# A change to a kernel

A Trainium2 kernel in raw Bass. Each change is traced through the code before it is run; then its result is given, and at the end why.

## The inputs

From the reference program:

~~~python
D_MODEL = 1024
BATCH = 1
SEQ = 512
DEPTH = 1
DEC_BATCH = 1
DEC_SEQ = 64
PAST_LEN = 256
CHUNK = 64
GLA_HEADS = 4
GLA_DK = 64
GLA_DV = 128
GLA_LOWRANK = 16
GLA_TAU = 16.0
GLA_BLOCK = 16
ATT_HEADS = 8
ATT_KV_HEADS = 2
ATT_HD = 64
IDX_HEADS = 4
IDX_DIM = 64
TOPK_MAX = 256
D_FF = 2816
EPS = 1e-6
GLA_QK = GLA_HEADS * GLA_DK
GLA_V = GLA_HEADS * GLA_DV
ATT_Q = ATT_HEADS * ATT_HD
ATT_KV = ATT_KV_HEADS * ATT_HD
MIX_WIDTH = GLA_V + ATT_Q
IN_WIDTH = 2 * GLA_QK + GLA_V + GLA_LOWRANK + GLA_V + ATT_Q + 2 * ATT_KV + IDX_HEADS * IDX_DIM + IDX_DIM + IDX_HEADS
kernel_name = 'hybrid_gla_dsa_macaron_stream_step'
_drawn_inputs = setup_inputs
def setup_inputs(seed: int = 0) -> dict:
    key = jax.random.key(seed)
    ks = iter(jax.random.split(key, 40))
    f32 = jnp.float32
    def nrm(shape, scale):
        return jax.random.normal(next(ks), shape, f32) * scale
    def gain(shape):
        return 1.0 + 0.02 * jax.random.normal(next(ks), shape, f32)
    D = D_MODEL
    return {
        'x_prompt': nrm((BATCH, SEQ, D), 1.0),
        'x_sample': nrm((DEC_BATCH, DEC_SEQ, D), 1.0),
        'c_prompt': nrm((BATCH, D), 1.0),
        'c_sample': nrm((DEC_BATCH, D), 1.0),
        'cache_k': nrm((DEPTH, DEC_BATCH, PAST_LEN, ATT_KV_HEADS, ATT_HD), 1.0),
        'cache_v': nrm((DEPTH, DEC_BATCH, PAST_LEN, ATT_KV_HEADS, ATT_HD), 1.0),
        'cache_idx_k': nrm((DEPTH, DEC_BATCH, PAST_LEN, IDX_DIM), 1.0),
        'state_gla': nrm((DEPTH, DEC_BATCH, GLA_HEADS, GLA_DK, GLA_DV), 0.5),
        'w_ada': nrm((DEPTH, D, 9 * D), 0.5 * D ** -0.5),
        'b_ada': nrm((DEPTH, 9 * D), 0.02),
        'g_ffn1': gain((DEPTH, D)),
        'w1_gate': nrm((DEPTH, D, D_FF), D ** -0.5),
        'w1_up': nrm((DEPTH, D, D_FF), D ** -0.5),
        'w1_down': nrm((DEPTH, D_FF, D), D_FF ** -0.5),
        'g_mix': gain((DEPTH, D)),
        'w_in': nrm((DEPTH, D, IN_WIDTH), D ** -0.5),
        'w_a2': nrm((DEPTH, GLA_LOWRANK, GLA_QK), GLA_LOWRANK ** -0.5),
        'b_a': nrm((DEPTH, GLA_QK), 0.1),
        'g_gla': gain((DEPTH, GLA_DV)),
        'g_q': gain((DEPTH, ATT_HD)),
        'g_k': gain((DEPTH, ATT_HD)),
        'w_out': nrm((DEPTH, MIX_WIDTH, D), MIX_WIDTH ** -0.5),
        'g_ffn2': gain((DEPTH, D)),
        'w2_gate': nrm((DEPTH, D, D_FF), D ** -0.5),
        'w2_up': nrm((DEPTH, D, D_FF), D ** -0.5),
        'w2_down': nrm((DEPTH, D_FF, D), D_FF ** -0.5),
        'g_out': gain((DEPTH, D)),
    }
def setup_inputs(seed=0):
    import zlib
    import numpy as np
    out = dict(_drawn_inputs(seed))
    spreads = {}
    factors = {'cache_k': 23.844,
     'state_gla': 3.783,
     'g_ffn1': 8.0,
     'g_gla': 179.603,
     'g_q': 200.0,
     'g_k': 25.048,
     'g_ffn2': 22.531,
     'g_out': 21.742,
     'cache_v': 8.0,
     'cache_idx_k': 6.005}
    for name, (base, spread) in spreads.items():
        noise = np.random.default_rng([zlib.crc32(name.encode()), seed]).standard_normal(out[name].shape)
        drawn = base * np.exp(spread * noise) if base else spread * noise
        out[name] = __import__('jax').numpy.asarray(drawn.astype(out[name].dtype))
    for name, factor in factors.items():
        out[name] = (out[name] * factor).astype(out[name].dtype)
    return out
~~~

## The kernel

This version passes the check below. Parts that the changes do not touch are left out, as marked.

~~~python
from contextlib import ExitStack
import numpy as np
import concourse.bass as bass
from concourse import mybir
ALU = mybir.AluOpType
ACT = mybir.ActivationFunctionType
F32 = mybir.dt.float32
F32R = mybir.dt.float32r
I32 = mybir.dt.int32
P = 128
D = 1024
KD = D // P
DFF = 2816
NF = DFF // P
NPROMPT = 512
NSAMPLE = 64
T = NPROMPT + NSAMPLE
HALF = T // 2
PAST = 256
LSAMPLE = PAST + NSAMPLE
CREDIT = 2
LAG = 4
SPARE = 2
GLA_HEADS, GLA_DK, GLA_DV, LOWRANK, GBLOCK = 4, 64, 128, 16, 16
TAU = 16.0
HEADS, KV_HEADS, HD = 8, 2, 64
PER_KV = HEADS // KV_HEADS
IDX_HEADS = 4
EPS = 1e-6
TOPK_PROMPT = min(256, NPROMPT // 4)
TOPK_SAMPLE = min(256, LSAMPLE // 4)
INADMISSIBLE = -3.0e38
TAKEN = -3.4e38
DROPPED = -1.0e30
IQ, IK, GA, AK, AV, AQ, GR, GQ, GK, GV = 0, 2, 3, 4, 5, 6, 10, 14, 16, 18
NZ = 22
BESIDE = (9 * KD - 2 * KD) // 2
MIXER_LOADS = 16 * 7
DOWN_PARTS = ((0, 6), (6, 5), (11, 6), (17, 5))
TILES = [(P * i, P, P * (i + 1), TOPK_PROMPT // 8) for i in range(4)] + [(NPROMPT, NSAMPLE, LSAMPLE, TOPK_SAMPLE // 8)]
SAMPLE = 4
ATTENTION_ORDER = (0, SAMPLE, 1, 2, 3)
CONST_AT = {}
# ... lines 44 to 46 left out
NCONST = sum(w for _, w in CONST_AT.values())
FAR = 1.0e30
FARTHEST = 3.4e38
def program(nc, I, O):
    with ExitStack() as ctx:
# ... lines 52 to 116 left out
        after = at[0]
# ... lines 118 to 124 left out
        v_tok = place("v_tok", [P, 2, 4 * GLA_DV])
        k_tok = place("k_tok", [P, 2 * P])
        k_block = place("k_block", [P, 8, 2 * P])
        attn = place("attn", [P, 2, GLA_HEADS, P])
        assert at[0] <= g_at
        k_dec = place("k_dec", [P, 2, T], F32, offset=cond_at)
# ... lines 131 to 134 left out
        def c(name, rows=P):
            a, w = CONST_AT[name]
            return const[0:rows, a:a + w]
        ident = c("ident")
# ... lines 139 to 145 left out
        acc = ctx.enter_context(nc.psum_tensor("acc", [P, 4, 512], F32))
        aux = ctx.enter_context(nc.psum_tensor("aux", [P, 4, 512], F32))
        def sem(name):
            return ctx.enter_context(nc.semaphore(name))
        def accumulator(b):
            return acc[:, 2 * b:2 * b + 2, 0:HALF]
# ... lines 152 to 159 left out
        def halves(ap):
            return ap.rearrange("p (a n) -> p a n", a=2)
# ... lines 162 to 182 left out
        qk_sq, qk_ss, qk_rms, qk_rstd, qk_wide, qk_ready, keys_joined = (
            sem(n) for n in ("qk_sq", "qk_ss", "qk_rms", "qk_rstd", "qk_wide", "qk_ready", "keys_joined"))
        v_turned, v_ready = sem("v_turned"), sem("v_ready")
        tok_made, tok_ready, block_ready, attn_made, attn_ready, u_made, s_ready, inter_made, o_ready, s_first = (
            sem(n) for n in ("tok_made", "tok_ready", "block_ready", "attn_made", "attn_ready", "u_made",
                             "s_ready", "inter_made", "o_ready", "s_first"))
        o_within, attn_zero, q_zero, q_apart = sem("o_within"), sem("attn_zero"), sem("q_zero"), sem("q_apart")
        gla_sq, gla_ss, gla_rms, gla_rstd, gla_wide, gla_scaled, gla_done = (
# ... lines 191 to 196 left out
        Y_POOL, Y_VECTOR = (1, 3, 6), (0, 2, 4, 5, 7)
# ... lines 198 to 200 left out
        SLOTS = len(TILES) * HEADS
        STEPS = T // GBLOCK
        PAIRS = SLOTS // 2
        BESIDE_Z = 12
        FIRST_UNIT = 14
        MIX_ORDER = (4, 5, 6, 7, 0, 1, 2, 3)
        def gla_steps(p):
            first = 10 + 5 * min(p - BESIDE_Z - 1, 2) + 4 * max(p - BESIDE_Z - 3, 0)
            if p == BESIDE_Z:
                return list(range(10))
            return list(range(first, first + (5 if p < BESIDE_Z + 3 else 4))) if p < PAIRS else []
        def pair_of(unit, quarter):
            place_in_order = 4 * (unit - FIRST_UNIT) + quarter - 4
            return (place_in_order // 2, place_in_order % 2) if place_in_order >= 0 else (-1, place_in_order % 2)
# ... lines 215 to 218 left out
        def state_slot(n):
            return (n + n // (NPROMPT // GBLOCK)) % 9
        def first_free(n):
            return n - 7 + n // (NPROMPT // GBLOCK)
# ... lines 223 to 304 left out
        def _(pool):
# ... lines 306 to 341 left out
            paired(Z0 + NZ, 2)
            pool.wait_ge(z_ready, NZ + SPARE)
            pool.wait_ge(split, WOUT + 2 + CREDIT)
            pool.memset(attn[:, :, :, :], 0.0).then_inc(attn_zero, 1)
            pool.wait_ge(attn_zero, 1)
            pool.wait_ge(mixer_in, MIXER_LOADS)
            for i, (t0, nt, _, _) in enumerate(TILES):
                for half in range(nt // (4 * GBLOCK)):
                    blocks = slice(4 * half, 4 * half + 4)
                    pool.wait_ge(tok_ready, i + 1)
                    if i:
                        pool.wait_ge(u_made, 8 * i - 4 + 4 * half)
                    pool.tensor_tensor(
                        k_block[0:nt, blocks, :],
                        k_tok[0:nt, :].rearrange("p (o n) -> p o n", o=1).to_broadcast([nt, 4, 2 * P]),
                        c("block", nt)[:, blocks].rearrange("p (n o) -> p n o", o=1).to_broadcast([nt, 4, 2 * P]),
                        ALU.mult).then_inc(block_ready, 1)
            paired(WOUT + 2, KD)
            ahead(FFN2, DOWN2, 0)
            pool.wait_ge(rstd_ready, 8)
            for n, k in enumerate(Y_POOL):
                pool.wait_ge(y_gained, n + 1)
                pool.tensor_tensor(y[:, k, :], y[:, k, :], rstd[:, :], ALU.mult).then_inc(y_pool_ready, 1)
        @block.scalar
        def _(act):
# ... lines 367 to 444 left out
            def z_pair(i):
                for j in range(2):
                    round_unit(i * 16 + (8 * Z0 + 32), i * 2 + (Z0 + 2 + j), j)
                    act.wait_ge(used, i * 2 + (Z0 + j + 1 + CREDIT))
                    act.activation(halves(z[:, bass.ds(i * 2 + j, 1), :].rearrange("p o n -> p (o n)")), accumulator(j),
                                   ACT.Copy).then_inc(z_ready, 1)
# ... lines 451 to 494 left out
            def exponential(m):
                g, kv, r = m // HEADS, m % 2, m // 2 % PER_KV
                _, nq, nk, _ = TILES[tile_of(m // 2)]
                act.wait_ge(s_biased, m + 1)
                if g >= 2 and m % HEADS == 0:
                    act.wait_ge(inverse_ready, g - 1)
                head = PER_KV * kv + r
                act.activation(prob(m)[0:nq, 0:nk], prob(m)[0:nq, 0:nk], ACT.Exp, scale=-1.0,
                               bias=least[0:nq, m % 4:m % 4 + 1],
                               accum_out=sums[0:nq, g % 2, head:head + 1]).then_inc(p_exp, 1)
            def turned(m):
                _, nq, nk, _ = TILES[tile_of(m // 2)]
                act.wait_ge(pT_made, m + 1)
                if m >= 4:
                    act.wait_ge(pv_made, m // 2 - 1)
                full, rest = nk // P, nk % P
                src = aux[:, 3, :].rearrange("p (n q) -> p n q", n=4)
                if rest:
                    act.activation(probs_t[0:rest, m % 4, full, 0:nq], src[0:rest, full, 0:nq], ACT.Copy)
                act.activation(probs_t[:, m % 4, 0:full, 0:nq], src[:, 0:full, 0:nq], ACT.Copy).then_inc(pT_ready, 1)
# ... lines 515 to 521 left out
            def pair_begun(p):
                if turned_group(p) is not None:
                    inverse_copied(turned_group(p))
                if 2 <= p < PAIRS + 2:
                    turned(2 * p - 3)
                if p < PAIRS:
                    exponential(2 * p)
            def pair_ended(p):
                if 1 <= p < PAIRS + 1:
                    turned(2 * p - 2)
                if p < PAIRS:
                    exponential(2 * p + 1)
            def between(u, q):
                if (u, q) == (4, 0):
                    index_weights()
                m = 8 * (u - 4) + 2 * q - 2
                if 0 <= m < 4 * IDX_HEADS:
                    positive_logits(m)
                    positive_logits(m + 1)
                if (u, q) == (6, 3):
                    log_decay()
                if (u, q) == (8, 2):
                    values_by_token()
                if (u, q) == (10, 0):
                    decay_factors()
                if (u, q) == (11, 2):
                    qk_root()
                if (u, q) == (19, 3):
                    queries_apart()
                p, half = pair_of(u, q)
                if 0 <= p < BESIDE_Z:
                    if half == 0:
                        pair_begun(p)
                    else:
                        pair_ended(p)
                if p == BESIDE_Z:
                    turned(2 * p - 3 + half)
            with act.Fori(0, 2) as i:
                z_pair(i)
            for u in range(4, NZ):
# ... lines 562 to 565 left out
                act.activation(halves(z[:, u, :]), accumulator(u % 2),
                               ACT.Silu if GR <= u < GR + 4 else ACT.Copy).then_inc(z_ready, 1)
                between(u, 3)
            def turned_tile(i):
                _, nt, _, _ = TILES[i]
                act.wait_ge(tok_made, i + 1)
                if i >= 2:
                    act.wait_ge(inter_made, 8 * (i - 1))
                if i:
                    act.wait_ge(block_ready, 2 * i)
                act.activation(v_tok[0:nt, i % 2, :], acc[0:nt, 0, :], ACT.Copy)
                act.activation(k_tok[0:nt, :], acc[0:nt, 1, 0:2 * P], ACT.Copy).then_inc(tok_ready, 1)
            def gla_out(i):
                t0, nt, _, _ = TILES[i]
                act.wait_ge(inter_made, min(8 * (i + 1), STEPS))
                act.activation(z[:, GV:GV + 4, t0:t0 + nt], acc[:, 2, :].rearrange("p (h n) -> p h n", h=4)[:, :, 0:nt],
                               ACT.Copy).then_inc(o_ready, 1)
            def gla_step(n):
                i, b = n // 8, n % 8
                if b == 2 and 1 <= i <= SAMPLE:
                    gla_out(i - 1)
                if b == 4 and i < SAMPLE:
                    turned_tile(i + 1)
                if n == STEPS + 2:
                    gla_out(SAMPLE)
                if (b == 6 and i) or n == STEPS + 3:
                    gla_root(i - 1 if n < STEPS + 3 else SAMPLE)
            def gla_root(t):
                t0, nt, _, _ = TILES[t]
                sums_of = acc[0:4, 1, 2 * P:2 * P + nt] if t < SAMPLE else aux[0:4, 0, 0:nt]
                act.wait_ge(gla_ss, t + 1)
                act.activation(rstd[0:4, t0:t0 + nt], sums_of, ACT.Sqrt, bias=eps[0:4, :], scale=1.0 / GLA_DV).then_inc(gla_rms, 1)
            turned_tile(0)
            for p in range(BESIDE_Z, PAIRS + 2):
                steps_here = gla_steps(p)
                if p == BESIDE_Z:
                    for n in steps_here[0:6]:
                        gla_step(n)
                    exponential(2 * p)
                    exponential(2 * p + 1)
                    for n in steps_here[6:]:
                        gla_step(n)
                else:
                    for q in range(4):
                        if q == 0:
                            pair_begun(p)
                        if q == 2:
                            pair_ended(p)
                        for n in steps_here[q:q + 1] + (steps_here[4:5] if q == 3 else []):
                            gla_step(n)
            act.wait_ge(att_ready, len(TILES))
            for k in range(4, KD):
                act.activation(h_hi[:, k, :], z[:, AQ + k - 4, :], ACT.Copy).then_inc(mix_rounded, 1)
            act.wait_ge(gla_done, len(TILES))
            for k in range(GLA_HEADS):
                act.activation(h_hi[:, k, :], z[:, GV + k, :], ACT.Copy).then_inc(mix_rounded, 1)
            with act.Fori(0, KD // 2) as i:
                for s in range(2):
# ... lines 624 to 631 left out
        def _(pe):
# ... lines 633 to 719 left out
            def z_pair(i):
                for j in range(2):
                    pe.wait_ge(z_ready, i * 2 + (j - 1 + SPARE))
                    product(i * 2 + (Z0 + j), j, j, h_hi, h_lo, range(KD))
# ... lines 724 to 772 left out
            def pair_scores(p):
                ti, r = tile_of(p), p % PER_KV
                t0, nq, nk, _ = TILES[ti]
                if p:
                    pe.wait_ge(s_biased, 2 * p)
                else:
                    pe.wait_ge(qk_ready, 5)
                if ti == SAMPLE and r == 0:
                    pe.wait_ge(keys_joined, 1)
                for kv in range(KV_HEADS):
                    rows = slice(HD * kv, HD * kv + HD)
                    keys = kT_sample[rows, :] if ti == SAMPLE else z[rows, AK, 0:nk]
                    pe.matmul(aux[0:nq, kv, 0:nk], z[rows, AQ + r, t0:t0 + nq], keys, start=True, stop=True).then_inc(s_made, 1)
            def turn(m):
                _, nq, nk, _ = TILES[tile_of(m // 2)]
                pe.wait_ge(p_exp, m + 1)
                if m:
                    pe.wait_ge(pT_ready, m)
                if m >= HEADS - 1:
                    pe.wait_ge(inverse_kept, (m + 1) // HEADS)
                for n in range(-(-nk // P)):
                    w = min(P, nk - P * n)
                    ins = pe.transpose(aux[0:w, 3, P * n:P * n + nq], prob(m)[0:nq, P * n:P * n + w], ident[0:nq, 0:nq])
                ins.then_inc(pT_made, 1)
            def weigh(p):
                ti, r = tile_of(p), p % PER_KV
                _, nq, nk, _ = TILES[ti]
                v = v_sample if ti == SAMPLE else v_prompt
                pe.wait_ge(pT_ready, 2 * p + 2)
                if r == 0 and p:
                    pe.wait_ge(att_ready, p // PER_KV)
                last = -(-nk // P) - 1
                for n in range(last + 1):
                    w = min(P, nk - P * n)
                    for kv in range(KV_HEADS):
                        rows = slice(HD * kv, HD * kv + HD)
                        ins = pe.matmul(aux[rows, 2, P * r:P * r + nq], v[0:w, n, rows], probs_t[0:w, (2 * p + kv) % 4, n, 0:nq],
                                        start=(n == 0), stop=(n == last), skip_group_check=True)
                ins.then_inc(pv_made, 1)
# ... lines 812 to 819 left out
            def pair_begun(p):
                if turned_group(p) is not None:
                    turn_inverse(turned_group(p))
                if 2 <= p < PAIRS + 2:
                    turn(2 * p - 3)
            def pair_ended(p):
                if 2 <= p < PAIRS + 2:
                    weigh(p - 2)
                if 1 <= p < PAIRS + 1:
                    turn(2 * p - 2)
                if p + 1 < PAIRS:
                    pair_scores(p + 1)
            def between(u, q):
                if (u, q) == (4, 0):
                    index_weights()
                m = 8 * (u - 4) + 2 * q - 2
                if 0 <= m < 4 * IDX_HEADS:
                    logits(m)
                    logits(m + 1)
                if u == 6 and q >= 2:
                    decay_inputs(q - 2)
                if (u, q) == (8, 2):
                    values_by_token()
                if (u, q) == (11, 2):
                    qk_sums()
                j = 4 * (u - 13) + q
                if 0 <= j < 5:
                    qk_spread_out(j)
                p, half = pair_of(u, q)
                if p < 0 and (u, q) == (FIRST_UNIT, 3):
                    pair_scores(0)
                if 0 <= p < BESIDE_Z:
                    if half == 0:
                        pair_begun(p)
                    else:
                        pair_ended(p)
                if p == BESIDE_Z:
                    if half == 0:
                        turn(2 * p - 3)
                    else:
                        weigh(p - 2)
                        turn(2 * p - 2)
            for u in range(4, NZ):
                pe.wait_ge(z_ready, u - 1 + SPARE)
                pe.wait_ge(split, Z0 + u + 1 + CREDIT)
# ... lines 865 to 871 left out
                    if q == 3:
                        ins.then_inc(used, 1)
                    between(u, q)
            def turn_tile(i):
                t0, nt, _, _ = TILES[i]
                if i:
                    pe.wait_ge(attn_ready, i)
                if i >= 3:
                    pe.wait_ge(gla_scaled, i - 2)
                for h in range(GLA_HEADS):
                    pe.transpose(acc[0:nt, 0, P * h:P * h + P], z[:, GV + h, t0:t0 + nt], ident)
                for j in range(2):
                    ins = pe.transpose(acc[0:nt, 1, P * j:P * j + P], z[:, GK + j, t0:t0 + nt], ident)
                ins.then_inc(tok_made, 1)
            def tile_scores(i):
                t0, nt, _, _ = TILES[i]
                pe.wait_ge(tok_ready, i + 1)
                for h in range(GLA_HEADS):
                    rows = slice(GLA_DK * (h % 2), GLA_DK * (h % 2) + GLA_DK)
                    ins = pe.matmul(acc[0:nt, h % 2, P * (h // 2):P * (h // 2) + nt], k_dec[rows, h // 2, t0:t0 + nt],
                                    z[rows, GQ + h // 2, t0:t0 + nt], start=True, stop=True)
                ins.then_inc(attn_made, 1)
            def addition(n):
                i, b = n // 8, n % 8
                _, nt, _, _ = TILES[i]
                pe.wait_ge(block_ready, 2 * i + b // 4 + 1)
                if n:
                    pe.wait_ge(s_ready, n)
                for h in range(GLA_HEADS):
                    rows = slice(GLA_DK * (h % 2), GLA_DK * (h % 2) + GLA_DK)
                    ins = pe.matmul(acc[rows, 3, P * (h // 2):P * (h // 2) + P], k_block[0:nt, b, GLA_DK * h:GLA_DK * (h + 1)],
                                    v_tok[0:nt, i % 2, P * h:P * h + P], start=True, stop=True)
                ins.then_inc(u_made, 1)
            def within(i):
                _, nt, _, _ = TILES[i]
                pe.wait_ge(attn_ready, i + 1)
                if i:
                    pe.wait_ge(o_ready, i)
                for h in range(GLA_HEADS):
                    at_h = P * h
                    ins = pe.matmul(acc[:, 2, at_h:at_h + nt], v_tok[0:nt, i % 2, P * h:P * h + P],
                                    attn[0:nt, i % 2, h, 0:nt], start=(h == 0), stop=False, skip_group_check=True)
                if nt < P:
                    ins.then_inc(o_within, 1)
                    pe.wait_ge(o_within, 1)
            def from_state(n):
                i, b = n // 8, n % 8
                t0 = TILES[i][0] + GBLOCK * b
                if n % (NPROMPT // GBLOCK) == 0:
                    pe.wait_ge(s_first, 1 + n // (NPROMPT // GBLOCK))
                else:
                    pe.wait_ge(s_ready, n)
                pe.wait_ge(q_zero, 2)
                pe.wait_ge(q_apart, 2)
                for j in range(2):
                    out = acc[:, 2, 2 * P * j:2 * P * (j + 1)].rearrange("p (r t) -> p r t", r=2)[:, :, GBLOCK * b:GBLOCK * (b + 1)]
                    ins = pe.matmul(out, state[:, j, state_slot(n), :], q_half[:, j, :, t0:t0 + GBLOCK],
                                    start=False, stop=(j == 1 and (b == 7 or n == STEPS - 1)), skip_group_check=True)
                ins.then_inc(inter_made, 1)
            def gla_addition(n):
                if n < STEPS:
                    addition(n)
            def tile_mean_square(i):
                t0, nt, _, _ = TILES[i]
                pe.wait_ge(gla_sq, i + 1)
                if i == SAMPLE:
                    pe.wait_ge(s_biased, SLOTS)
                elif i + 2 < len(TILES):
                    pe.wait_ge(tok_ready, i + 3)
                else:
                    pe.wait_ge(attn_ready, len(TILES))
                sums_of = acc[0:4, 1, 2 * P:2 * P + nt] if i < SAMPLE else aux[0:4, 0, 0:nt]
                for h in range(GLA_HEADS):
                    ins = pe.matmul(sums_of, gla_sum[:, h, :], q_half[:, h // 2, h % 2, t0:t0 + nt],
                                    start=(h == 0), stop=(h == GLA_HEADS - 1))
                ins.then_inc(gla_ss, 1)
            def gla_spread_out(i):
                t0, nt, _, _ = TILES[i]
                pe.wait_ge(gla_rstd, i + 1)
                if i < 3:
                    pe.wait_ge(attn_ready, i + 3)
                    out = acc[:, 0, :]
                else:
# ... lines 955 to 959 left out
            def gla_step(n):
                i, b = n // 8, n % 8
                if b == 2 and n < STEPS:
                    within(i)
                if 2 <= n < STEPS + 2:
                    from_state(n - 2)
                if b == 3 and i < SAMPLE:
                    turn_tile(i + 1)
                if (b == 5 and i) or n == STEPS + 3:
                    tile_mean_square(i - 1 if n < STEPS + 3 else SAMPLE)
                if b == 1 and i >= 2 and n < STEPS:
                    gla_spread_out(i - 2)
                if b == 7 and i < SAMPLE:
                    if i:
                        pe.wait_ge(gla_rms, i)
                    tile_scores(i + 1)
            pe.wait_ge(gla_in_ready, 2)
            pe.wait_ge(z_ready, NZ + SPARE)
            turn_tile(0)
            tile_scores(0)
            for p in range(BESIDE_Z, PAIRS + 2):
                steps_here = gla_steps(p)
                if p == BESIDE_Z:
                    for n in steps_here:
                        gla_addition(n)
                        gla_step(n)
                        if n == 6:
                            pair_scores(p + 1)
                else:
                    for q in range(4):
                        if q == 0:
                            pair_begun(p)
                        if q == 1:
                            weigh(p - 2)
                        if q == 2 and p < PAIRS + 1:
                            turn(2 * p - 2)
                        if q == 3 and p + 1 < PAIRS:
                            pair_scores(p + 1)
                        for n in steps_here[q:q + 1] + (steps_here[4:5] if q == 3 else []):
                            gla_addition(n)
                            gla_step(n)
                if p == PAIRS:
                    gla_spread_out(3)
            gla_spread_out(SAMPLE)
            pe.wait_ge(gla_scaled, 3)
            pe.wait_ge(gla_rms, 4)
            pe.wait_ge(attn_ready, len(TILES))
            pe.wait_ge(o_ready, len(TILES))
            pe.wait_ge(s_ready, STEPS)
            product_pair(WOUT, mix_ready, 0, MIX_ORDER)
            with pe.Fori(1, KD // 2) as i:
# ... lines 1011 to 1016 left out
        def _(vec):
# ... lines 1018 to 1190 left out
            def top_eight(i):
                _, nq, nk, _ = TILES[i]
                n = i - 1
                if taken[0]:
                    vec.wait_ge(top_taken, taken[0])
                vec.max(top[0:nq, n, :], score[0:nq, n, 0:nk]).then_inc(top_found, 1)
                taken[0] += 1
                vec.wait_ge(top_found, taken[0])
                vec.match_replace(score[0:nq, n, 0:nk], top[0:nq, n, :], score[0:nq, n, 0:nk], TAKEN).then_inc(top_taken, 1)
# ... lines 1200 to 1234 left out
            def gla_inputs():
                vec.wait_ge(exp_ready, 4)
                vec.wait_ge(z_ready, GV + SPARE)
                for j in range(2):
                    mark(vec.scalar_tensor_tensor(z[:, GQ + j, :], z[:, GQ + j, :], GLA_DK ** -0.5, exp_q[:, j, :], ALU.mult, ALU.mult))
                    mark(vec.tensor_tensor(k_dec[:, j, :], z[:, GK + j, :], exp_k[:, j, :], ALU.mult))
                    vec.wait_ge(vec_step, steps[0])
                    vec.tensor_tensor(z[:, GK + j, :], z[:, GK + j, :], exp_end[:, j, :], ALU.mult).then_inc(gla_in_ready, 1)
                vec.wait_ge(gla_in_ready, 2)
                mark(vec.memset(state[:, :, 0, :], 0.0))
                vec.wait_ge(vec_step, steps[0])
                vec.sem_inc(s_first, 1)
            def selection(i):
                _, nq, nk, _ = TILES[i]
                vec.wait_ge(top_taken, taken[0])
                first_dist = 384 - (P * i if i != SAMPLE else PAST)
                settle(vec.tensor_scalar(score[0:nq, i - 1, 0:nk], score[0:nq, i - 1, 0:nk], 0.5 * (INADMISSIBLE + TAKEN), FAR,
                                         ALU.is_gt, ALU.mult))
                settle(vec.tensor_tensor(score[0:nq, i - 1, 0:nk], score[0:nq, i - 1, 0:nk],
                                         c("dist", nq)[:, first_dist:first_dist + nk], ALU.add))
            def tile_mask(i):
                _, nt, _, _ = TILES[i]
                vec.wait_ge(attn_made, i + 1)
                if i >= 2:
                    vec.wait_ge(inter_made, 8 * (i - 1))
                mask = c("causal", nt)[:, 0:nt].bitcast(I32).rearrange("p (o n) -> p o n", o=1).to_broadcast([nt, 2, nt])
                for r in range(2):
                    ins = vec.copy_predicated(attn[0:nt, i % 2, r:4:2, 0:nt], mask,
                                              acc[0:nt, r, 0:2 * P].rearrange("p (h n) -> p h n", h=2)[:, :, 0:nt])
                ins.then_inc(attn_ready, 1)
            def new_state(n):
                if n == NPROMPT // GBLOCK:
                    vec.wait_ge(inter_made, first_free(n))
                    settle(vec.tensor_copy(state[:, :, state_slot(n), :], state_in[:, :, :]))
                    vec.sem_inc(s_first, 1)
                elif n:
                    vec.wait_ge(s_ready, n)
                vec.wait_ge(u_made, n + 1)
                if first_free(n) > 0:
                    vec.wait_ge(inter_made, first_free(n))
                old, new = state_slot(n), (state_slot(n) + 1) % 9
                for j in range(2):
                    ins = vec.scalar_tensor_tensor(state[:, j, new, :], state[:, j, old, :], etot[:, j, n:n + 1],
                                                   acc[:, 3, P * j:P * j + P], ALU.mult, ALU.add)
                ins.then_inc(s_ready, 1)
            def gla_step(n):
                if n == 0:
                    vec.wait_ge(attn_zero, 1)
                    tile_mask(0)
                if n < STEPS:
                    new_state(n)
                if (n % 8 == 4 and n >= 8) or n == STEPS + 3:
                    tile_squares(n // 8 - 1 if n < STEPS + 3 else SAMPLE)
                if n % 8 == 7 and n // 8 < SAMPLE:
                    tile_mask(n // 8 + 1)
                if n % 8 == 7 and n >= 8:
                    gla_inverse(n // 8 - 1)
                if n % 8 == 1 and 16 < n < STEPS:
                    gla_finish(n // 8 - 2)
# ... lines 1294 to 1298 left out
            def gla_inverse(t):
                t0, nt, _, _ = TILES[t]
                vec.wait_ge(gla_rms, t + 1)
                vec.reciprocal(rstd[0:4, t0:t0 + nt], rstd[0:4, t0:t0 + nt]).then_inc(gla_rstd, 1)
            def gla_finish(t):
                t0, nt, _, _ = TILES[t]
                wide_root = acc[:, 0, :] if t < 3 else aux[:, 1 if t == 3 else 0, :]
                o = z[:, GV:GV + 4, t0:t0 + nt]
                vec.wait_ge(gla_wide, t + 1)
                vec.scalar_tensor_tensor(o, o, gain_gla, wide_root.rearrange("p (h n) -> p h n", h=4)[:, :, 0:nt],
                                         ALU.mult, ALU.mult).then_inc(gla_scaled, 1)
                vec.wait_ge(gla_scaled, t + 1)
                vec.tensor_tensor(o, o, z[:, GR:GR + 4, t0:t0 + nt], ALU.mult).then_inc(gla_done, 1)
            def far_scores(m):
                ti, kv, r = tile_of(m // 2), m % 2, m // 2 % PER_KV
                _, nq, nk, _ = TILES[ti]
                far = bias0[0:nq, 0:nk] if ti == 0 else score[0:nq, ti - 1, 0:nk]
                vec.wait_ge(s_made, m + 1)
                if m >= 4:
                    vec.wait_ge(pT_made, m - 3)
                vec.tensor_tensor_reduce(prob(m)[0:nq, 0:nk], aux[0:nq, kv, 0:nk], far, 2.0 ** -(PER_KV * kv + r + 1), FARTHEST,
                                         ALU.add, ALU.min, least[0:nq, m % 4:m % 4 + 1]).then_inc(s_biased, 1)
            def inverse_rows(g):
                _, nq, _, _ = TILES[ATTENTION_ORDER[g]]
                vec.wait_ge(p_exp, HEADS * (g + 1))
                if g:
                    vec.wait_ge(inverse_turned, g)
                settle(vec.reciprocal(inverse[0:nq, :], sums[0:nq, g % 2, :]))
                wide_inverse = inverse[0:nq, :].rearrange("p (k r) -> p r k", k=KV_HEADS)
                vec.tensor_copy(inverse_row[0:nq, :, :, :],
                                wide_inverse.rearrange("p r (k o) -> p r k o", o=1).to_broadcast([nq, PER_KV, KV_HEADS, HD])
                                ).then_inc(inverse_ready, 1)
            def attended(g):
                t0, nq, _, _ = TILES[ATTENTION_ORDER[g]]
                vec.wait_ge(pv_made, PER_KV * (g + 1))
                vec.wait_ge(inverse_kept, g + 1)
                vec.tensor_tensor(z[:, AQ:AQ + 4, t0:t0 + nq], aux[:, 2, :].rearrange("p (r q) -> p r q", r=4)[:, :, 0:nq],
                                  inverse_t[:, :, 0:nq], ALU.mult).then_inc(att_ready, 1)
            selection(SAMPLE)
            for p in range(BESIDE_Z):
# ... lines 1339 to 1343 left out
                    attended((p - 6) // PER_KV)
                if p < 6:
                    top_eight(1)
                    top_eight(2 + p % 2)
                if p == 5:
                    selection(1)
                if p == 6:
                    gla_inputs()
                if p == 7:
                    top_eight(2)
                    top_eight(3)
                if p >= 8:
                    top_eight(2 + p % 2)
                    top_eight(3 - p % 2)
                    top_eight(2 + p % 2)
            for p in range(BESIDE_Z, PAIRS + 1):
                steps_here = gla_steps(p)
                if p == BESIDE_Z:
                    for n in steps_here[0:6]:
                        gla_step(n)
                        top_eight(2)
                        top_eight(3)
                    selection(2)
                    far_scores(2 * p)
                    far_scores(2 * p + 1)
                    inverse_rows(p // PER_KV - 1)
                    for n in steps_here[6:]:
                        gla_step(n)
                    selection(3)
                else:
                    for q in range(5):
                        if q < 2 and p < PAIRS:
                            far_scores(2 * p + q)
                        if q == 2 and p % PER_KV == 0:
                            inverse_rows(p // PER_KV - 1)
                        if q == 1 and p >= 14 and (p - 6) % PER_KV == 0:
                            attended((p - 6) // PER_KV)
                        for n in steps_here[q:q + 1]:
                            gla_step(n)
            gla_inverse(SAMPLE)
            gla_finish(3)
            attended(4)
# ... lines 1386 to 1410 left out
def constants():
    p = np.arange(P)
    out = np.zeros((P, NCONST), np.float32)
    def put(name, value, rows=P):
# ... lines 1415 to 1419 left out
    put("carry", np.tile(np.arange(T) % GBLOCK != 0, (P, 1)))
# ... lines 1421 to 1433 left out
INPUTS = {
# ... lines 1435 to 1440 left out
OUTPUTS = {"yT": (P, KD, T), "kT": (P, T), "vT": (P, T), "ikT": (HD, T), "state_prompt": (P, 2, GLA_DV),
           "state_sample": (P, 2, GLA_DV)}
def laid_out(v):
# ... lines 1444 to 1458 left out
    out["small"] = np.stack([np.tile(v["g_q"][0], 2), np.tile(v["g_k"][0], 2), v["g_gla"][0],
# ... lines 1460 to 1481 left out
def kernel(**inputs):
# ... lines 1483 to 1485 left out
    given = {n: nc.dram_tensor(f"{n}_in", shape, F32, kind="ExternalInput").ap() for n, shape in INPUTS.items()}
    made = {n: nc.dram_tensor(f"{n}_out", shape, F32, kind="ExternalOutput").ap() for n, shape in OUTPUTS.items()}
# ... lines 1488 to 1492 left out
    first, second = (r[n].transpose(1, 0, 2).reshape(1, 1, GLA_HEADS, GLA_DK, GLA_DV)
                     for n in ("state_prompt_out", "state_sample_out"))
# ... lines 1495 to 1498 left out
~~~

## The check

Each version is built for the chip and then run in the instruction-level simulator with its race detector on. The run must end, and the outputs must be finite and agree with the reference within bounds. A version can fail by a data race, a semaphore race, a deadlock, NaN or inf, wrong values, a read of memory that it has not written, or a refusal by the build. The simulator fills memory that was never written with NaN and refuses most reads of bytes that still belong to an earlier tile.

## Change 1, to the kernel above

~~~diff
--- before.py
+++ after.py
@@ -183,8 +183,8 @@
         qk_sq, qk_ss, qk_rms, qk_rstd, qk_wide, qk_ready, keys_joined = (
             sem(n) for n in ("qk_sq", "qk_ss", "qk_rms", "qk_rstd", "qk_wide", "qk_ready", "keys_joined"))
         v_turned, v_ready = sem("v_turned"), sem("v_ready")
-        tok_made, tok_ready, block_ready, attn_made, attn_ready, u_made, s_ready, inter_made, o_ready, s_first = (
-            sem(n) for n in ("tok_made", "tok_ready", "block_ready", "attn_made", "attn_ready", "u_made",
+        v_made, v_kept, k_made, tok_ready, block_ready, attn_made, attn_ready, u_made, s_ready, inter_made, o_ready, s_first = (
+            sem(n) for n in ("v_made", "v_kept", "k_made", "tok_ready", "block_ready", "attn_made", "attn_ready", "u_made",
                              "s_ready", "inter_made", "o_ready", "s_first"))
         o_within, attn_zero, q_zero, q_apart = sem("o_within"), sem("attn_zero"), sem("q_zero"), sem("q_apart")
         gla_sq, gla_ss, gla_rms, gla_rstd, gla_wide, gla_scaled, gla_done = (
@@ -205,10 +205,9 @@
         FIRST_UNIT = 14
         MIX_ORDER = (4, 5, 6, 7, 0, 1, 2, 3)
         def gla_steps(p):
-            first = 10 + 5 * min(p - BESIDE_Z - 1, 2) + 4 * max(p - BESIDE_Z - 3, 0)
-            if p == BESIDE_Z:
-                return list(range(10))
-            return list(range(first, first + (5 if p < BESIDE_Z + 3 else 4))) if p < PAIRS else []
+            return list(range(5 * (p - BESIDE_Z), 5 * (p - BESIDE_Z) + 5)) if p < PAIRS else []
+        def addition_place(n):
+            return acc[:, 1 + n // 2 % 2 * 2, 2 * P * (n % 2):2 * P * (n % 2 + 1)]
         def pair_of(unit, quarter):
             place_in_order = 4 * (unit - FIRST_UNIT) + quarter - 4
             return (place_in_order // 2, place_in_order % 2) if place_in_order >= 0 else (-1, place_in_order % 2)
@@ -350,7 +349,7 @@
                     blocks = slice(4 * half, 4 * half + 4)
                     pool.wait_ge(tok_ready, i + 1)
                     if i:
-                        pool.wait_ge(u_made, 8 * i - 4 + 4 * half)
+                        pool.wait_ge(u_made, 4 * i - 2 + 2 * half)
                     pool.tensor_tensor(
                         k_block[0:nt, blocks, :],
                         k_tok[0:nt, :].rearrange("p (o n) -> p o n", o=1).to_broadcast([nt, 4, 2 * P]),
@@ -554,8 +553,6 @@
                         pair_begun(p)
                     else:
                         pair_ended(p)
-                if p == BESIDE_Z:
-                    turned(2 * p - 3 + half)
             with act.Fori(0, 2) as i:
                 z_pair(i)
             for u in range(4, NZ):
@@ -566,15 +563,18 @@
                 act.activation(halves(z[:, u, :]), accumulator(u % 2),
                                ACT.Silu if GR <= u < GR + 4 else ACT.Copy).then_inc(z_ready, 1)
                 between(u, 3)
-            def turned_tile(i):
+            def kept_values(i):
                 _, nt, _, _ = TILES[i]
-                act.wait_ge(tok_made, i + 1)
+                act.wait_ge(v_made, i + 1)
                 if i >= 2:
                     act.wait_ge(inter_made, 8 * (i - 1))
+                act.activation(v_tok[0:nt, i % 2, :], acc[0:nt, 0, :], ACT.Copy).then_inc(v_kept, 1)
+            def kept_keys(i):
+                _, nt, _, _ = TILES[i]
+                act.wait_ge(k_made, i + 1)
                 if i:
                     act.wait_ge(block_ready, 2 * i)
-                act.activation(v_tok[0:nt, i % 2, :], acc[0:nt, 0, :], ACT.Copy)
-                act.activation(k_tok[0:nt, :], acc[0:nt, 1, 0:2 * P], ACT.Copy).then_inc(tok_ready, 1)
+                act.activation(k_tok[0:nt, :], acc[0:nt, 0, 0:2 * P], ACT.Copy).then_inc(tok_ready, 1)
             def gla_out(i):
                 t0, nt, _, _ = TILES[i]
                 act.wait_ge(inter_made, min(8 * (i + 1), STEPS))
@@ -584,34 +584,35 @@
                 i, b = n // 8, n % 8
                 if b == 2 and 1 <= i <= SAMPLE:
                     gla_out(i - 1)
+                if b == 3 and i < SAMPLE:
+                    kept_values(i + 1)
                 if b == 4 and i < SAMPLE:
-                    turned_tile(i + 1)
+                    kept_keys(i + 1)
                 if n == STEPS + 2:
                     gla_out(SAMPLE)
                 if (b == 6 and i) or n == STEPS + 3:
                     gla_root(i - 1 if n < STEPS + 3 else SAMPLE)
             def gla_root(t):
                 t0, nt, _, _ = TILES[t]
-                sums_of = acc[0:4, 1, 2 * P:2 * P + nt] if t < SAMPLE else aux[0:4, 0, 0:nt]
+                sums_of = acc[0:4, 0, 0:nt] if t < SAMPLE else aux[0:4, 0, 0:nt]
                 act.wait_ge(gla_ss, t + 1)
                 act.activation(rstd[0:4, t0:t0 + nt], sums_of, ACT.Sqrt, bias=eps[0:4, :], scale=1.0 / GLA_DV).then_inc(gla_rms, 1)
-            turned_tile(0)
+            kept_values(0)
             for p in range(BESIDE_Z, PAIRS + 2):
                 steps_here = gla_steps(p)
                 if p == BESIDE_Z:
-                    for n in steps_here[0:6]:
-                        gla_step(n)
-                    exponential(2 * p)
-                    exponential(2 * p + 1)
-                    for n in steps_here[6:]:
+                    pair_begun(p)
+                    kept_keys(0)
+                    pair_ended(p)
+                    for n in steps_here:
                         gla_step(n)
                 else:
-                    for q in range(4):
+                    for q in range(5):
                         if q == 0:
                             pair_begun(p)
                         if q == 2:
                             pair_ended(p)
-                        for n in steps_here[q:q + 1] + (steps_here[4:5] if q == 3 else []):
+                        for n in steps_here[q:q + 1]:
                             gla_step(n)
             act.wait_ge(att_ready, len(TILES))
             for k in range(4, KD):
@@ -853,12 +854,6 @@
                         pair_begun(p)
                     else:
                         pair_ended(p)
-                if p == BESIDE_Z:
-                    if half == 0:
-                        turn(2 * p - 3)
-                    else:
-                        weigh(p - 2)
-                        turn(2 * p - 2)
             for u in range(4, NZ):
                 pe.wait_ge(z_ready, u - 1 + SPARE)
                 pe.wait_ge(split, Z0 + u + 1 + CREDIT)
@@ -872,35 +867,41 @@
                     if q == 3:
                         ins.then_inc(used, 1)
                     between(u, q)
-            def turn_tile(i):
+            def turn_values(i):
                 t0, nt, _, _ = TILES[i]
                 if i:
                     pe.wait_ge(attn_ready, i)
                 if i >= 3:
                     pe.wait_ge(gla_scaled, i - 2)
                 for h in range(GLA_HEADS):
-                    pe.transpose(acc[0:nt, 0, P * h:P * h + P], z[:, GV + h, t0:t0 + nt], ident)
+                    ins = pe.transpose(acc[0:nt, 0, P * h:P * h + P], z[:, GV + h, t0:t0 + nt], ident)
+                ins.then_inc(v_made, 1)
+            def turn_keys(i):
+                t0, nt, _, _ = TILES[i]
+                pe.wait_ge(v_kept, i + 1)
                 for j in range(2):
-                    ins = pe.transpose(acc[0:nt, 1, P * j:P * j + P], z[:, GK + j, t0:t0 + nt], ident)
-                ins.then_inc(tok_made, 1)
+                    ins = pe.transpose(acc[0:nt, 0, P * j:P * j + P], z[:, GK + j, t0:t0 + nt], ident)
+                ins.then_inc(k_made, 1)
             def tile_scores(i):
                 t0, nt, _, _ = TILES[i]
                 pe.wait_ge(tok_ready, i + 1)
                 for h in range(GLA_HEADS):
                     rows = slice(GLA_DK * (h % 2), GLA_DK * (h % 2) + GLA_DK)
-                    ins = pe.matmul(acc[0:nt, h % 2, P * (h // 2):P * (h // 2) + nt], k_dec[rows, h // 2, t0:t0 + nt],
+                    ins = pe.matmul(acc[0:nt, 0, P * h:P * h + nt], k_dec[rows, h // 2, t0:t0 + nt],
                                     z[rows, GQ + h // 2, t0:t0 + nt], start=True, stop=True)
                 ins.then_inc(attn_made, 1)
-            def addition(n):
-                i, b = n // 8, n % 8
+            def additions(n):
+                i = n // 8
                 _, nt, _, _ = TILES[i]
-                pe.wait_ge(block_ready, 2 * i + b // 4 + 1)
-                if n:
-                    pe.wait_ge(s_ready, n)
-                for h in range(GLA_HEADS):
-                    rows = slice(GLA_DK * (h % 2), GLA_DK * (h % 2) + GLA_DK)
-                    ins = pe.matmul(acc[rows, 3, P * (h // 2):P * (h // 2) + P], k_block[0:nt, b, GLA_DK * h:GLA_DK * (h + 1)],
-                                    v_tok[0:nt, i % 2, P * h:P * h + P], start=True, stop=True)
+                pe.wait_ge(block_ready, 2 * i + n % 8 // 4 + 1)
+                if n >= 4:
+                    pe.wait_ge(s_ready, n - 2)
+                for b in (n % 8, n % 8 + 1):
+                    for h in range(GLA_HEADS):
+                        rows = slice(GLA_DK * (h % 2), GLA_DK * (h % 2) + GLA_DK)
+                        ins = pe.matmul(addition_place(b)[rows, P * (h // 2):P * (h // 2) + P],
+                                        k_block[0:nt, b, GLA_DK * h:GLA_DK * (h + 1)],
+                                        v_tok[0:nt, i % 2, P * h:P * h + P], start=True, stop=True)
                 ins.then_inc(u_made, 1)
             def within(i):
                 _, nt, _, _ = TILES[i]
@@ -929,8 +930,8 @@
                                     start=False, stop=(j == 1 and (b == 7 or n == STEPS - 1)), skip_group_check=True)
                 ins.then_inc(inter_made, 1)
             def gla_addition(n):
-                if n < STEPS:
-                    addition(n)
+                if n < STEPS and n % 2 == 0:
+                    additions(n)
             def tile_mean_square(i):
                 t0, nt, _, _ = TILES[i]
                 pe.wait_ge(gla_sq, i + 1)
@@ -940,7 +941,8 @@
                     pe.wait_ge(tok_ready, i + 3)
                 else:
                     pe.wait_ge(attn_ready, len(TILES))
-                sums_of = acc[0:4, 1, 2 * P:2 * P + nt] if i < SAMPLE else aux[0:4, 0, 0:nt]
+                    pe.wait_ge(gla_scaled, i)
+                sums_of = acc[0:4, 0, 0:nt] if i < SAMPLE else aux[0:4, 0, 0:nt]
                 for h in range(GLA_HEADS):
                     ins = pe.matmul(sums_of, gla_sum[:, h, :], q_half[:, h // 2, h % 2, t0:t0 + nt],
                                     start=(h == 0), stop=(h == GLA_HEADS - 1))
@@ -964,7 +966,9 @@
                 if 2 <= n < STEPS + 2:
                     from_state(n - 2)
                 if b == 3 and i < SAMPLE:
-                    turn_tile(i + 1)
+                    turn_values(i + 1)
+                if b == 4 and i < SAMPLE:
+                    turn_keys(i + 1)
                 if (b == 5 and i) or n == STEPS + 3:
                     tile_mean_square(i - 1 if n < STEPS + 3 else SAMPLE)
                 if b == 1 and i >= 2 and n < STEPS:
@@ -975,18 +979,19 @@
                     tile_scores(i + 1)
             pe.wait_ge(gla_in_ready, 2)
             pe.wait_ge(z_ready, NZ + SPARE)
-            turn_tile(0)
-            tile_scores(0)
+            turn_values(0)
             for p in range(BESIDE_Z, PAIRS + 2):
                 steps_here = gla_steps(p)
                 if p == BESIDE_Z:
+                    pair_begun(p)
+                    turn_keys(0)
+                    pair_ended(p)
+                    tile_scores(0)
                     for n in steps_here:
                         gla_addition(n)
                         gla_step(n)
-                        if n == 6:
-                            pair_scores(p + 1)
                 else:
-                    for q in range(4):
+                    for q in range(5):
                         if q == 0:
                             pair_begun(p)
                         if q == 1:
@@ -995,7 +1000,7 @@
                             turn(2 * p - 2)
                         if q == 3 and p + 1 < PAIRS:
                             pair_scores(p + 1)
-                        for n in steps_here[q:q + 1] + (steps_here[4:5] if q == 3 else []):
+                        for n in steps_here[q:q + 1]:
                             gla_addition(n)
                             gla_step(n)
                 if p == PAIRS:
@@ -1257,11 +1262,9 @@
                 vec.wait_ge(attn_made, i + 1)
                 if i >= 2:
                     vec.wait_ge(inter_made, 8 * (i - 1))
-                mask = c("causal", nt)[:, 0:nt].bitcast(I32).rearrange("p (o n) -> p o n", o=1).to_broadcast([nt, 2, nt])
-                for r in range(2):
-                    ins = vec.copy_predicated(attn[0:nt, i % 2, r:4:2, 0:nt], mask,
-                                              acc[0:nt, r, 0:2 * P].rearrange("p (h n) -> p h n", h=2)[:, :, 0:nt])
-                ins.then_inc(attn_ready, 1)
+                mask = c("causal", nt)[:, 0:nt].bitcast(I32).rearrange("p (o n) -> p o n", o=1).to_broadcast([nt, GLA_HEADS, nt])
+                vec.copy_predicated(attn[0:nt, i % 2, :, 0:nt], mask,
+                                    acc[0:nt, 0, :].rearrange("p (h n) -> p h n", h=4)[:, :, 0:nt]).then_inc(attn_ready, 1)
             def new_state(n):
                 if n == NPROMPT // GBLOCK:
                     vec.wait_ge(inter_made, first_free(n))
@@ -1269,13 +1272,13 @@
                     vec.sem_inc(s_first, 1)
                 elif n:
                     vec.wait_ge(s_ready, n)
-                vec.wait_ge(u_made, n + 1)
+                vec.wait_ge(u_made, n // 2 + 1)
                 if first_free(n) > 0:
                     vec.wait_ge(inter_made, first_free(n))
                 old, new = state_slot(n), (state_slot(n) + 1) % 9
                 for j in range(2):
                     ins = vec.scalar_tensor_tensor(state[:, j, new, :], state[:, j, old, :], etot[:, j, n:n + 1],
-                                                   acc[:, 3, P * j:P * j + P], ALU.mult, ALU.add)
+                                                   addition_place(n)[:, P * j:P * j + P], ALU.mult, ALU.add)
                 ins.then_inc(s_ready, 1)
             def gla_step(n):
                 if n == 0:
@@ -1344,42 +1347,31 @@
                     attended((p - 6) // PER_KV)
                 if p < 6:
                     top_eight(1)
-                    top_eight(2 + p % 2)
+                    top_eight(2)
+                    top_eight(3)
                 if p == 5:
                     selection(1)
                 if p == 6:
                     gla_inputs()
-                if p == 7:
+                if p >= 7:
                     top_eight(2)
                     top_eight(3)
-                if p >= 8:
-                    top_eight(2 + p % 2)
-                    top_eight(3 - p % 2)
-                    top_eight(2 + p % 2)
+                    top_eight(2)
+                    top_eight(3)
+            selection(2)
             for p in range(BESIDE_Z, PAIRS + 1):
                 steps_here = gla_steps(p)
+                for q in range(5):
+                    if q < 2 and p < PAIRS:
+                        far_scores(2 * p + q)
+                    if q == 2 and p % PER_KV == 0:
+                        inverse_rows(p // PER_KV - 1)
+                    if q == 1 and p >= 14 and (p - 6) % PER_KV == 0:
+                        attended((p - 6) // PER_KV)
+                    for n in steps_here[q:q + 1]:
+                        gla_step(n)
                 if p == BESIDE_Z:
-                    for n in steps_here[0:6]:
-                        gla_step(n)
-                        top_eight(2)
-                        top_eight(3)
-                    selection(2)
-                    far_scores(2 * p)
-                    far_scores(2 * p + 1)
-                    inverse_rows(p // PER_KV - 1)
-                    for n in steps_here[6:]:
-                        gla_step(n)
                     selection(3)
-                else:
-                    for q in range(5):
-                        if q < 2 and p < PAIRS:
-                            far_scores(2 * p + q)
-                        if q == 2 and p % PER_KV == 0:
-                            inverse_rows(p // PER_KV - 1)
-                        if q == 1 and p >= 14 and (p - 6) % PER_KV == 0:
-                            attended((p - 6) // PER_KV)
-                        for n in steps_here[q:q + 1]:
-                            gla_step(n)
             gla_inverse(SAMPLE)
             gla_finish(3)
             attended(4)
~~~

### Trace

1. Hunks in order.
- Semaphores: `tok_made` goes; `v_made`, `v_kept`, `k_made` arrive.
- `gla_steps`: five steps per pair; `addition_place` puts additions in `acc` banks 1 and 3.
- Pool: the `u_made` threshold on `k_block` is halved.
- ACT and PE `between`: the `p == BESIDE_Z` branch goes.
- ACT: `turned_tile` splits into `kept_values` and `kept_keys`, both from bank 0; `gla_root` reads bank 0; the `p == BESIDE_Z` block is reordered.
- PE: `turn_tile` splits; `tile_scores` puts all heads in bank 0; `additions` covers two blocks; `tile_mean_square` uses bank 0 and adds a `gla_scaled` wait; the `p == BESIDE_Z` block is reordered.
- Vector: `tile_mask` becomes one `copy_predicated`; `new_state` waits `u_made` at `n // 2 + 1`; the `top_eight` schedule and the loop from `BESIDE_Z` change.

2. Are all steps still covered? `PAIRS` is 20 and `STEPS` is 36. p = 12 gives 0..4, p = 13 gives 5..9, p = 19 gives 35..39. The last step needed is `STEPS + 3` = 39. Vector uses `range(5)` with `steps_here[q:q + 1]` at every p; ACT and PE use it for p > 12 and run all of `steps_here` at p = 12, so none is dropped.

3. Additions. n = 0 writes bank 1, columns 0:256 and 256:512; n = 2 writes bank 3; n = 4 returns to bank 1 and waits `s_ready` 2, meaning steps 0 and 1 have been read. n = 34 (pair 17, bank 3) waits 32, so steps 30 and 31 are read. Vector at step n waits `u_made` n // 2 + 1: 1 for n = 0 and 1, 18 for n = 35; there are 18 increments. Writer and reader use the same function, so places agree.

4. `k_block`: tile 1, half 0 waits `u_made` 2, which is pairs 0 and 1, blocks 0..3 of tile 0; half 1 waits 4. Tile 4, half 0 waits 14, blocks 0..3 of tile 3. These close.

5. Bank 0 reuse. `turn_keys` waits `v_kept` i + 1, so the values are copied first. `tile_scores` waits `tok_ready` i + 1. For i = 1, `turn_values(2)` waits `attn_ready` 2, so the scores of tile 1 are consumed. The sums of tile 0 at n = 13 wait `tok_ready` 3, and `tile_scores(2)` at n = 15 waits `gla_rms` 1. For tile 3's sums, the new `gla_scaled` 3 covers the wide root of tile 2. The body of `gla_spread_out` is partly left out; its printed wait is `attn_ready` i + 3.

6. `tile_scores` row groups. Even heads contract rows 0:64 and odd heads rows 64:128. The old output index `h % 2` gave each its own bank; now all go to `acc[0:nt, 0, ...]` on the same partitions. The Trainium skill's PSUM page states that two TensorE writes from different row tiles of one tiling mode into one bank and quadrant collide, and that software must synchronise them. Nothing stands between these four matmuls. This is a hazard, provided the run gets that far.

7. `top_eight` counts. Each of tiles 2 and 3 needs 128 // 8 = 16 rounds. p = 0..5 gives 6, p = 6 gives none, p = 7..11 gives 10. Both reach 16 before `selection(2)`; `selection(3)` comes after p = 12, and tile 3 is first used at p = 16. The `score` read by `far_scores(24)` belongs to tile 2, already selected.

8. The attention work of p = 12 on PE. Order:
`pair_begun(p)`, `turn_keys(0)`, `pair_ended(p)`, `tile_scores(0)`.
`pair_ended(12)` ends in `if p + 1 < PAIRS: pair_scores(p + 1)`, so it issues `pair_scores(13)`. There, `pe.wait_ge(s_biased, 2 * p)` asks for 26. Only `far_scores` increments `s_biased` in the printed lines, once per m, and `exponential(m)` waiting m + 1 agrees with that count. So 26 needs `far_scores(25)`.

9. Where does Vector issue `far_scores(25)`? In the new loop at p = 12: q = 0 does `far_scores(24)` and then `gla_step(0)`; q = 1 does `far_scores(25)`. So `gla_step(0)` must pass first. It waits `attn_zero` 1, then `tile_mask(0)` runs `vec.wait_ge(attn_made, i + 1)`, asking for 1.

10. Who raises `attn_made`? Only the last matmul of `tile_scores`. The first call is `tile_scores(0)`, after `pair_ended(12)` on PE. So PE holds at `s_biased` 26 with 25 reached, and Vector holds at `attn_made` 1 with 0 reached. Each wait lies ahead, on its own queue, of the instruction that the other needs.

11. Might an earlier call break this? `pair_scores(12)` is issued by `pair_ended(11)` in `between`, so `far_scores(24)` can run and reach 25. Could the left-out Vector lines for p < 12 already issue m = 25? The old code called `far_scores(2 * p)` and `far_scores(2 * p + 1)` explicitly for p = 12, and the new loop calls both itself, so the earlier loop stops at m = 23. The old PE block ran `tile_scores(0)` before its loop and issued `pair_scores(p + 1)` only after step 6, while the old Vector made both `far_scores` between steps 5 and 6. The new order has lost that agreement.

12. Can PE get past the wait by reordering? The tensor engine page of the Trainium skill allows only weight loads to be pulled ahead of matmuls; matmuls stay in program order. `tile_scores(0)` also carries its own wait behind this one. Vector's queue is strict FIFO. The cycle does not depend on timing.

13. The other waits PE meets first at p = 12 can be met: `turn_keys(0)` needs `v_kept` 1 from `kept_values(0)`, ahead of ACT's `pair_begun`; `weigh(10)` needs `pT_ready` 22; `turn(22)` needs `p_exp` 23, whose exponential ACT issues before p = 12. ACT itself later waits `s_biased` 26 in `exponential(25)` and stops too, as a consequence.

14. Ranking. The PE and Vector cycle at p = 12 is certain on every schedule and is met before the first `tile_scores`, so the row-tile hazard of step 6 is never executed. The forecast is a hang: PE waiting for `s_biased` 26, Vector for `attn_made` 1.

Verdict before the run: it deadlocks (chance of passing: 3 in 100).

### Result

The version deadlocked.

~~~text
DeadlockException: Deadlock detected!
simulate(): machine quiescent with 46 timeline(s) still parked — deadlock:
  core 0 I-1565: parked on SemWait { wait: SyncWait { sync_type: semaphore, id: 194, ant_name: Some("s_biased"), wait_mode: sem_ge_imm, wait_value: Some(26), wait_reg: None }, receive_overhead_ns: 8 }
  core 0 I-4450: parked on SemWait { wait: SyncWait { sync_type: semaphore, id: 194, ant_name: Some("s_biased"), wait_mode: sem_ge_imm, wait_value: Some(26), wait_reg: None }, receive_overhead_ns: 29 }
[cut]
~~~

## Trying a fix

Steps 8 to 10 found it: the `s_biased` 26 in both lines printed before the cut fits `pair_scores(13)` and `exponential(25)`, starved because `gla_step(0)` precedes `far_scores(25)`. Vector must issue both scores first; step 6's row tiles also need a wait between them.

~~~diff
--- before.py
+++ after.py
@@ -886,5 +886,8 @@
                 t0, nt, _, _ = TILES[i]
                 pe.wait_ge(tok_ready, i + 1)
-                for h in range(GLA_HEADS):
+                for h in (0, 2, 1, 3):
+                    if h == 1:
+                        ins.then_inc(attn_made, 1)
+                        pe.wait_ge(attn_made, 2 * i + 1)
                     rows = slice(GLA_DK * (h % 2), GLA_DK * (h % 2) + GLA_DK)
                     ins = pe.matmul(acc[0:nt, 0, P * h:P * h + nt], k_dec[rows, h // 2, t0:t0 + nt],
@@ -1260,5 +1263,5 @@
             def tile_mask(i):
                 _, nt, _, _ = TILES[i]
-                vec.wait_ge(attn_made, i + 1)
+                vec.wait_ge(attn_made, 2 * i + 2)
                 if i >= 2:
                     vec.wait_ge(inter_made, 8 * (i - 1))
@@ -1363,5 +1366,8 @@
                 steps_here = gla_steps(p)
                 for q in range(5):
-                    if q < 2 and p < PAIRS:
+                    if q == 0 and p == BESIDE_Z:
+                        far_scores(2 * p)
+                        far_scores(2 * p + 1)
+                    elif q < 2 and BESIDE_Z < p < PAIRS:
                         far_scores(2 * p + q)
                     if q == 2 and p % PER_KV == 0:
~~~

`far_scores(25)` needs only `s_made` 26 and `pT_made` 22, both raised before `pair_ended(12)`; PE then reaches `tile_scores(0)` and `additions(0)`, whose `u_made` 1 `gla_step(0)` also needs. `attn_made` now counts two per tile, and `tile_mask` asks for both. The printed waits of later pairs close when followed through. What remains is a left-out reader of `attn_made`, or a bank conflict in left-out lines. A pass is likely. Chance of passing: 85 in 100.

The patched version passed the check.

The simulator run confirms that the patched order finishes; it was not run on a chip. The Vector hunk removes the wait cycle; no run tested the `tile_scores` wait alone, so its need rests on the rule cited in step 6, not on a run. Given up: `gla_step(0)` before `far_scores(25)`, and overlap of even and odd heads. "Vector must issue both scores first" is too strong: PE could also issue `pair_scores(13)` after `tile_scores(0)` and `additions(0)`. The forecast leaves left-out readers of `attn_made` open.

## Why change 1 failed

The rule comes from the code: no wait may need an increment queued behind a wait that depends on it. The earlier kernel kept it by running `tile_scores(0)` before PE's loop and `pair_scores(p + 1)` only after `n == 6`, with both `far_scores` after step 5. The Trainium skill's tensor engine page states that only weight loads are pulled ahead and that Vector's queue is strict FIFO, so a chip should hang too (not run).

The trace in hindsight. The forecast before the run was right. Steps 8 to 10 decided it, and they hold.

Step 11 inferred from the printed calls at p = 12, not from the left-out Vector lines, that the earlier loop stops at m = 23. The result settles that 26 was not reached, and the patched version issues m = 24 and 25 explicitly. Step 13 did not test the left-out `turned_group`, which decides whether `pair_begun(12)` has inverse work; the pass of the patched version agrees with PE getting through `pair_begun(12)`. Step 5 calls `attn_ready` i + 3 the printed wait of `gla_spread_out`; `gla_rstd` i + 1 is printed there too, which does not change the forecast.

Step 9 stops at `attn_made`, but `gla_step(0)` also needs `u_made` 1 from `additions(0)`, which comes after `pair_ended(12)` as well. Moving `tile_scores(0)` alone ahead of `pair_ended(12)` would therefore leave a cycle.

Step 6's hazard, two row tiles writing bank 0 unsynchronised, was never reached by the failing version. The patched version waits between even and odd heads, so no run shows the hazard itself.

To carry over. When work of two chains is reordered on in-order engines, pair each moved wait with its increment and check, on every engine that the chain crosses, whether any wait in front of that increment depends on work behind the moved wait, including the waits inside reused helpers such as `pair_ended`.
